# A change to a kernel

A Trainium2 kernel in raw Bass. Each change is traced through the code before it is run; then its result is given, and at the end why.

## The inputs

From the reference program:

~~~python
D_MODEL = 2048
BATCH = 1
SEQ = 256
DEPTH = 1
D_A = D_MODEL // 2
HEAD_SIZE = 64
N_HEADS_A = D_A // HEAD_SIZE
LORA_W = 64
LORA_A = 64
D_B = D_MODEL // 2
CONV_GROUPS = 16
CONV_WIDTH = 3
N_BRANCH = 2
RMS_EPS = 1e-6
GN_EPS = 64e-5
COLS_A = 3 * D_A + LORA_W + LORA_A
OFF_ZA = COLS_A
OFF_B = OFF_ZA + D_A
OFF_GATE = OFF_B + 4 * D_B
N_IN = OFF_GATE + N_BRANCH * D_MODEL
D_MIX = D_MODEL
D_HYENA = D_MIX // 2
D_ATTN = D_MIX - D_HYENA
N_DIFF_HEADS = 8
DIFF_HEAD_DIM = D_ATTN // (2 * N_DIFF_HEADS)
VAL_DIM = 2 * DIFF_HEAD_DIM
D_QK = 2 * N_DIFF_HEADS * DIFF_HEAD_DIM
D_IN = 3 * D_HYENA + 2 * D_QK + N_DIFF_HEADS * VAL_DIM
ROT_DIM = DIFF_HEAD_DIM // 4
ROPE_THETA = 500000.0
Q_BLOCK = 128
HYENA_ORDER = 2
SHORT_CONV = 3
FILTER_EMB = 33
FILTER_HIDDEN = 64
N_DIRS = 2
DECAY_TARGET = 1e-2
FAST_DECAY_PCT = 0.3
SLOW_DECAY_PCT = 1.5
MIN_DECAY = math.log(DECAY_TARGET) / SLOW_DECAY_PCT
MAX_DECAY = math.log(DECAY_TARGET) / FAST_DECAY_PCT
D_FF = 5632
LN_EPS = 1e-5
def setup_inputs(seed=0):
    out = dict(first_inputs(seed))
    for name, value in second_inputs(seed + 1).items():
        if name != "x":
            out[name + "_2"] = value
    return out
def setup_inputs(seed=0):
    import zlib
    import numpy as np
    out = dict(_drawn_inputs(seed))
    spreads = {}
    factors = {'ada_b': 3.705,
     'post_gain': 3.101,
     'w2': 3.316,
     'k_k': 8.0,
     'k_a': 3.841,
     'lnx_gain': 5.289,
     'lnx_bias': 8.0,
     'hyena_norm_g_2': 3.64,
     'lambda_q1_2': 4.078,
     'lambda_k1_2': 8.0,
     'lambda_k2_2': 8.0,
     'subln_g_2': 4.487,
     'ln2_b_2': 2.816,
     'ln3_b_2': 2.87}
    for name, (base, spread) in spreads.items():
        noise = np.random.default_rng([zlib.crc32(name.encode()), seed]).standard_normal(out[name].shape)
        drawn = base * np.exp(spread * noise) if base else spread * noise
        out[name] = __import__('jax').numpy.asarray(drawn.astype(out[name].dtype))
    for name, factor in factors.items():
        out[name] = (out[name] * factor).astype(out[name].dtype)
    return out
~~~

## The kernel

This version passes the check below. Parts that the changes do not touch are left out, as marked.

~~~python
from contextlib import ExitStack
import math
import numpy as np
import concourse.bass as bass
from concourse import mybir
F32 = mybir.dt.float32
F32R = mybir.dt.float32r
ALU = mybir.AluOpType
ACT = mybir.ActivationFunctionType
AX = mybir.AxisListType
ds = bass.ds
P = 128
T = 256
TT = T // P
D = 2048
KT = D // P
NB = 512
DA = 1024
HP = DA // P
LORA = 64
COLS_A = 3 * DA + 2 * LORA
OFF_ZA = COLS_A
OFF_B = OFF_ZA + DA
OFF_ZB = OFF_B + 3 * DA
OFF_GATE = OFF_B + 4 * DA
N_IN = OFF_GATE + 2 * D
# ... lines 27 to 29 left out
RMS_EPS = 1e-6
# ... lines 31 to 41 left out
H_LORA = 0
H_FIRST = H_LORA + 2
H_IN = H_FIRST + 16
IN_BLOCKS = (N_IN - 2 * LORA) // NB
H_PAB = H_IN + 8 * (IN_BLOCKS - 2)
# ... lines 47 to 55 left out
B_FIRST = 1
B_IN = B_FIRST + 2
B_PAB = B_IN + IN_BLOCKS - 2
B_OUT = B_PAB + 8
# ... lines 60 to 65 stand in the diff
B_FFN2 = B_OUT2 + 8
def build(nc, A, out):
    ctx = ExitStack()
    with ctx:
        def sb(name, shape, dt=F32):
            return ctx.enter_context(nc.sbuf_tensor(name, shape, dt))
        def sem(name):
            return ctx.enter_context(nc.semaphore(name))
# ... lines 74 to 81 left out
        ones = sb("ones", [P, P])
        small = sb("small", [P, 128])
        arena = sb("arena", [P, 25600])
        ps = ctx.enter_context(nc.psum_tensor("ps", [P, 8, NB], F32))
        def at(off, *dims):
            v = arena[:, off:off + math.prod(dims)]
            if len(dims) == 1:
                return v
            names = " ".join("abcd"[:len(dims)])
            return v.rearrange(f"p ({names}) -> p {names}", **dict(zip("abcd", dims)))
        def acc(block):
            b = 2 * (block % 2)
            return ps[:, b:b + 2, :]
        def tp(n):
            return ps[:, 4 + n, :]
        XRES = at(0, TT, D)
        SRC = at(4096, TT, D)
        SUM = at(8192, TT, D)
# ... lines 100 to 103 left out
        y_cat = nc.dram_tensor("y_cat", [T, D], F32).ap()
        filt = nc.dram_tensor("filt", [2, 2, P, 4 * NB], F32).ap()
        mod_gate = nc.dram_tensor("mod_gate", [1, D], F32).ap()
        hy_out = nc.dram_tensor("hy_out", [T, DA], F32).ap()
        def wait_alone(eng, semaphore, value):
            eng.wait_ge(s_ones, 1)
# ... lines 110 to 124 left out
        stg_ready = sem("stg_ready")
        stg_out = [sem(f"stg_out{n}") for n in range(2)]
        s_const = sem("s_const")
        s_rows = sem("s_rows")
# ... lines 129 to 134 stand in the diff
        mod_cols = sem("mod_cols")
        mod_row = sem("mod_row")
        mod_row_sb = sem("mod_row_sb")
        mod_stored = sem("mod_stored")
        mod_scale = sem("mod_scale")
        x_in = sem("x_in")
# ... lines 141 to 147 left out
        f_sd0 = sem("f_sd0")
# ... lines 149 to 151 left out
        f_st = sem("f_st")
        zero_rows = sem("zero_rows")
        zero_st = sem("zero_st")
        def load_chunk(sp, i, per, h, src):
            slot = h // 2 % 4
# ... lines 157 to 163 stand in the diff
            if h >= H_END:
                return
            slot = h // 2 % 4
            if h % 2 == 0:
# ... lines 168 to 170 left out
            act.activation(whi[:, h % 4, :], raw[:, slot, h % 2 * 2 * NB:(h % 2 + 1) * 2 * NB], ACT.Copy)\
               .then_inc(hi_ready, 1)
        def split_lo(dve, i, per, h):
            if h >= H_END:
                return
            dve.wait_ge(hi_ready, i * per + (h + 1))
            dve.tensor_tensor(wlo[:, h % 4, :], raw[:, h // 2 % 4, h % 2 * 2 * NB:(h % 2 + 1) * 2 * NB],
                              whi[:, h % 4, :].bitcast(F32), ALU.subtract).then_inc(lo_ready, 1)
        def products(pe, i, per, h, xh, xl, banks, first, last, cols=NB, part=None):
# ... lines 180 to 185 left out
            for k in ks:
                for t in range(TT):
                    ts = slice(t * P, (t + 1) * P)
                    dst = banks[:, t, 0:cols]
                    pe.matmul(dst, xh[:, k, ts], hi[:, k, :], start=first and k == 0, stop=False)
# ... lines 191 to 200 left out
        def transpose_group(pe, n, src, k):
            if n >= 4:
                pe.wait_ge(tp_lo, n - 3)
            for j in range(2):
                for t in range(TT):
                    mm = pe.transpose(tp(n % 4)[:, j * T + t * P:j * T + (t + 1) * P],
                                      src[:, t, (k + j) * P:(k + j + 1) * P], ident[:, :])
            mm.then_inc(tp_ready, 1)
        def take_hi(act, n, k):
            act.wait_ge(tp_ready, n + 1)
            act.activation(ahi[:, k:k + 2, :], tp(n % 4).rearrange("p (k t) -> p k t", k=2), ACT.Copy)\
# ... lines 212 to 216 left out
        G_H, G_Y, G_M, G_X1 = 0, 8, 16, 24
        G_FFN1 = 32
        G_X2 = G_FFN1 + 2 * FB
# ... lines 220 to 228 stand in the diff
        HFB = at(15360, 2, TT, NB)
        SD = at(17408, 2, TT, NB)
        KST = at(19456, 4, NB)
# ... lines 232 to 238 left out
        CACT = at(22664, 32)
        MODC = at(22696, 32)
        GROW = at(22728, 2048)
        HTMP = at(24776, 2, T)
        COEF = small[:, 0:32]
        STATS = small[:, 64:112].rearrange("p (t s v) -> p t s v", t=TT, s=4)
        MV = small[:, 112:116].rearrange("p (t v) -> p t v", t=TT)
        MSQ = small[:, 116:118]
        RSTD = small[:, 118:120]
        RTMP = small[:, 120:122]
        ada_w = A["ada_w"].rearrange("(k p) n -> p k n", p=P)
        w_in = A["w_in"].rearrange("(k p) n -> p k n", p=P)
        wk = {n: A[n].rearrange("(k p) n -> p k n", p=P) for n in
              ("p_a", "p_b", "w_out", "ffn1_w_gate_2", "ffn1_w_up_2", "ffn1_w_down_2", "w_in_2", "w_out_2",
               "ffn2_w_gate_2", "ffn2_w_up_2", "ffn2_w_down_2")}
        HY = 3 * DA
        block = ctx.enter_context(nc.Block())
        @block.sync
        def _(sp):
            sp.dma_start(ident[:, :], A["ident"]).then_inc(s_const, 16)
            sp.dma_start(ROWS[0:16, :], A["c"].rearrange("a (k p) -> (a k) p", p=P)).then_inc(s_rows, 16)
# ... lines 260 to 266 stand in the diff
                  .then_inc(ada_in[n % 4], 16)
            load_chunk(sp, 0, 0, H_LORA, w_in[:, :, 3 * DA:3 * DA + P])
            def load_block(i, per, h, w, col):
                for q in range(4):
                    load_chunk(sp, i, per, h + 2 * q, w[:, 4 * q:4 * q + 4, ds(col, NB)])
            for b in range(2):
                load_block(0, 0, H_FIRST + 8 * b, w_in, b * NB)
            with sp.Fori(0, 2) as i:
                for b in range(2):
                    load_block(i, 16, H_IN + 8 * b, w_in, i * (2 * NB) + (2 + b) * NB)
            with sp.Fori(0, 9) as i:
                for b in range(2):
                    load_block(i, 16, H_IN + 32 + 8 * b, w_in, i * (2 * NB) + (OFF_ZA + b * NB))
            with sp.Fori(0, 4) as i:
                for n, w in enumerate(("p_b", "p_a")):
                    for q in range(2):
                        load_chunk(sp, i, 8, H_PAB + 4 * n + 2 * q, wk[w][:, 4 * q:4 * q + 4, ds(i * NB, NB)])
            with sp.Fori(0, 2) as i:
                for b in range(2):
                    load_block(i, 16, H_OUT + 8 * b, wk["w_out"], i * (2 * NB) + b * NB)
            def load_ffn(h0, gate, up, down):
                load_block(0, 0, h0, wk[gate], 0)
                load_block(0, 0, h0 + 8, wk[up], 0)
                with sp.Fori(0, FB - 1) as i:
                    load_block(i, 24, h0 + 16, wk[gate], i * NB + NB)
                    load_block(i, 24, h0 + 24, wk[up], i * NB + NB)
                    for n in range(4):
                        load_chunk(sp, i, 24, h0 + 32 + 2 * n, wk[down][:, ds(i * 4, 4), n * NB:(n + 1) * NB])
                for n in range(4):
                    load_chunk(sp, 0, 0, h0 + 24 * FB - 8 + 2 * n,
                               wk[down][:, 4 * FB - 4:4 * FB, n * NB:(n + 1) * NB])
            load_ffn(H_FFN1, "ffn1_w_gate_2", "ffn1_w_up_2", "ffn1_w_down_2")
            with sp.Fori(0, 2) as i:
# ... lines 300 to 303 left out
            for part in range(2):
                with sp.Fori(0, 2) as i:
                    for b in range(2):
                        for q in range(2):
                            k = 8 * part + 4 * q
                            load_chunk(sp, i, 8, H_OUT2 + 16 * part + 4 * b + 2 * q,
                                       wk["w_out_2"][:, k:k + 4, ds(i * (2 * NB) + b * NB, NB)])
# ... lines 311 to 404 left out
        YB = at(22144, TT, DA)
        YA = at(4096, TT, DA)
# ... lines 407 to 409 left out
        GB = at(R5, 3, D)
# ... lines 411 to 413 left out
        NG = at(R5 + 4096, 2, D)
        AQ = at(8192, TT, DA)
        AK = at(10240, TT, DA)
        AV = SRC[:, :, DA:D]
# ... lines 418 to 424 left out
        HG = at(24576, DA)
# ... lines 426 to 434 left out
        AO2 = at(22528, TT, DA)
# ... lines 436 to 440 left out
        def _(pool):
            pool.memset(ones[:, :], 1.0).then_inc(s_ones, 1)
            for dst, src in ((ZT[0:33, :], A["hy_zt"]), (FW[0:33, 0, :], A["filt_w1_2"]),
                             (FW[0:64, 1, :], A["filt_w2_2"]), (FW[0:64, 2, :], A["filt_w3_2"]),
                             (FCOL[0:64, 0:4], A["filt_cols"]), (WOF[0:64, :], A["filt_w_out_2"]),
                             (FC, A["dft"][0].rearrange("(t p) f -> p t f", p=P)),
                             (FS, A["dft"][1].rearrange("(t p) f -> p t f", p=P)),
                             (BROW[0:1, :, :], A["hyena_bias_2"].rearrange("(a n) c -> a n c", a=1))):
                pool.dma_start(dst, src).then_inc(f_in, 16)
            for r in range(2):
# ... lines 451 to 456 stand in the diff
                    if u:
                        pool.wait_ge(f_sd0, u)
                    for d in range(2):
                        pool.dma_start(DEC[:, d], A["hy_decay"][d].rearrange("(t p) n -> p t n", p=P)
# ... lines 461 to 482 stand in the diff
            for a, w in enumerate((LIN[:, 0], LIN[:, 1])):
                pool.dma_start(w, tokens(proj1[2 - a:T + 2 - a, 3 * DA:3 * DA + P])).then_inc(w_lora, 16)
            pool.dma_start(MUL, A["mu_lora"].rearrange("a n -> (a n)").partition_broadcast(P)).then_inc(w_lora, 16)
            pool.dma_start(MASKS, A["masks"]).then_inc(w_kin, 16)
            def load_pair(i, p):
                for a, w in enumerate((CUR[p % 2], PRV[p % 2])):
                    for t in range(TT):
                        pool.dma_start(w[:, t], proj1[2 - a + t * P:2 - a + (t + 1) * P, 0:3 * DA]
                                       .rearrange("r (q n) -> r q n", q=3)[:, :, ds(i * (2 * P) + p * P, P)])\
                            .then_inc(w_in_s[p % 2], 16)
                pool.dma_start(PRM[p % 2], A["wkv_rows"][:, ds(i * (2 * P) + p * P, P)].partition_broadcast(P))\
                    .then_inc(w_in_s[p % 2], 16)
                pool.dma_start(WA[p % 2][0:LORA + 1], A["lora_w"].rearrange("a k n -> k a n")
                               [:, :, ds(i * (2 * P) + p * P, P)]).then_inc(w_in_s[p % 2], 16)
# ... lines 497 to 504 left out
            def load_conv(c, ns):
                def cols(back, off):
                    return tokens(proj1[2 - back:T + 2 - back, off + c * P:off + (c + 1) * P])
                for n in ns:
                    if n < 3:
                        pool.dma_start(CG[:, n], cols(n, OFF_B + DA)).then_inc(cv_in, 16)
                        pool.dma_start(HB[:, n], cols(n, OFF_B + 2 * DA)).then_inc(cv_in, 16)
                    else:
                        pool.dma_start(ZB, cols(0, OFF_ZB)).then_inc(cv_in, 16)
                        pool.dma_start(BG, cols(0, OFF_B)).then_inc(cv_in, 16)
                        pool.dma_start(CW, A["conv_w"][:, c * P:(c + 1) * P].partition_broadcast(P))\
                            .then_inc(cv_in, 16)
            def conv(c, step):
# ... lines 518 to 532 left out
                else:
# ... lines 534 to 537 left out
                    pool.dma_start(tokens(y_cat)[:, :, DA + c * P:DA + (c + 1) * P], CY).then_inc(cv_out, 16)
            def pair(i, p, c=None):
# ... lines 540 to 543 left out
                pool.dma_start(ZA, p1[:, :, ds(i * (2 * P) + (OFF_ZA + p * P), P)]).then_inc(w_za, 16)
                for lv in range(5):
# ... lines 546 to 552 left out
                    if lv == 2:
                        store_block(i, 2, 9 + 2 * p, B_IN + 6 + 2 * p,
                                    p1[:, :, ds(i * (4 * NB) + (OFF_ZA + (2 + 2 * p) * NB), NB)])
# ... lines 556 to 565 left out
                if not more:
                    pool.wait_ge(cv_out, 16 * 8)
                    pool.dma_start(YB, tokens(y_cat)[:, :, DA:D]).then_inc(yb_in, 16)
                wait_alone(pool, w_yo, i * 2 + (p + 2))
                pool.dma_start(tokens(y_cat)[:, :, ds(i * (2 * P) + p * P, P)],
                               YS.rearrange("p (t h) n -> p t (h n)", t=TT)).then_inc(w_st, 16)
                if c is not None and more:
                    load_conv(c + 2, range(4))
                store_block(i, 2, 10 + 2 * p, B_IN + 7 + 2 * p,
                            p1[:, :, ds(i * (4 * NB) + (OFF_ZA + (3 + 2 * p) * NB), NB)])
# ... lines 576 to 585 stand in the diff
            pool.wait_ge(stg_out[1], 16 * 8)
            pool.wait_ge(stg_out[0], 16 * 9)
            load_conv(0, range(4))
            for j in range(HP // 2, HP):
                pair(j // 2, j % 2, 2 * j - HP)
            pool.wait_ge(w_st, 16 * HP)
            pool.dma_start(YA, tokens(y_cat)[:, :, 0:DA]).then_inc(ya_in, 16)
            pool.wait_ge(stg_out[0], 16 * 13)
            pool.wait_ge(stg_out[1], 16 * 12)
            pool.sem_inc(m_done, 1)
            with pool.Fori(0, 4) as i:
                wait_alone(pool, m_done, i + 1)
# ... lines 598 to 604 stand in the diff
            def norm_rows(n, g, b):
                if n:
                    pool.wait_ge(x_done, 2 * n)
                for j, name in enumerate((g, b)):
                    pool.dma_start(NG[:, j], rows(A[name][0], P)).then_inc(n_bc, 16)
            pool.wait_ge(x1_done, 2)
            pool.memset(SUM, 0.0).then_inc(ff_zero, 1)
            norm_rows(0, "ln1_g_2", "ln1_b_2")
            p2 = tokens(proj2[1:T + 1, :])
            with pool.Fori(0, 2) as i:
                for b in range(2):
                    store_block(i, 1, 25 + b, B_IN2 + b, p2[:, :, ds(i * (2 * NB) + b * NB, NB)])
            def load_input(u):
                if u:
                    pool.wait_ge(hy_z, u)
                off = u % 3 * DA + u // 3 * NB
                pool.dma_start(HW, A["hyena_rows"][:, off:off + NB].partition_broadcast(P)).then_inc(hy_in, 16)
# ... lines 622 to 633 left out
            store_block(0, 0, 29, B_HY, p2[:, :, 4 * NB:5 * NB])
            pool.wait_ge(stg_out[1], 16 * (12 + 3))
            load_input(2)
            store_block(0, 0, 30, B_HY + 1, p2[:, :, 5 * NB:6 * NB])
            load_spectrum(0)
            pool.wait_ge(stg_out[0], 16 * (13 + 3))
            for n in range(4):
                pool.dma_start(TAB[:, n], A["dft"][n].rearrange("(t p) f -> p t f", p=P)).then_inc(hy_tab, 16)
            pool.dma_start(HG, rows(A["hyena_norm_g_2"][0], P)).then_inc(hy_tab, 16)
# ... lines 643 to 649 left out
            pool.dma_start(ROPE, A["rope"].rearrange("a (t p) f -> p a t f", p=P)).then_inc(at_in, 16)
            pool.dma_start(LAM, A["lambdas"].partition_broadcast(P)).then_inc(at_in, 16)
            pool.dma_start(SUBG, rows(A["subln_g_2"][0], P)).then_inc(at_in, 16)
# ... lines 653 to 655 left out
            pool.memset(SUM, 0.0).then_inc(ff_zero, 1)
# ... lines 657 to 661 left out
            for st, n in ((f_st, 64), (zero_rows, 64), (mod_stored, 16)):
                pool.wait_ge(st, n)
        @block.scalar
        def _(act):
            act.wait_ge(rows_t, 1)
            act.activation(CACT[:, 16:32], tp(0)[:, 0:16], ACT.Sigmoid).then_inc(c_sig, 1)
            for n in range(3):
                act.wait_ge(f_arg, n + 1)
                act.activation((H1, H2, H1)[n][0:64, :], KST[0:64, 0, 0:T], ACT.Sin).then_inc(f_sin, 1)
            for u in range(4):
                act.wait_ge(f_k, u + 1)
# ... lines 673 to 681 stand in the diff
                act.wait_ge(tp_ready, G_H + g + 1)
                for j in range(2):
                    k = 2 * g + j
# ... lines 685 to 687 left out
            def stage(i, per, h_end, s, blk, cols=NB):
# ... lines 689 to 691 left out
                act.activation(STG[:, s % 2, :, 0:cols], acc(blk)[:, :, 0:cols], ACT.Copy)\
# ... lines 693 to 699 left out
            for b in range(2):
                split_hi_block(0, 0, H_FIRST + 8 * b)
                stage(0, 0, H_FIRST + 8 * b + 8, 1 + b, B_FIRST + b)
            with act.Fori(0, 2) as i:
                for b in range(2):
                    split_hi_block(i, 16, H_IN + 8 * b)
                    stage(i, 16, H_IN + 8 * b + 8, 3 + b, B_IN + b)
# ... lines 707 to 712 stand in the diff
                    if b and q == 2:
                        act.wait_ge(w_lorat, 1)
                        act.activation(LORAW[0:LORA, :], tp(0)[0:LORA, 0:T], ACT.Copy).then_inc(w_loras, 1)
                        act.activation(LORAA[0:LORA, :], tp(1)[0:LORA, 0:T], ACT.Copy).then_inc(w_loras, 1)
                stage(0, 0, H_IN + 32 + 8 * b + 8, 7 + b, B_IN + 4 + b)
# ... lines 718 to 721 left out
            def pair(i, p, conv):
                h0, s0, blk = H_IN + 48 + 16 * p, 9 + 2 * p, B_IN + 6 + 2 * p
# ... lines 724 to 735 left out
                for t in range(TT):
                    act.wait_ge(w_t4p, i * 4 + (2 * p + t + 1))
                    act.activation(T4[:, t].rearrange("p a n -> p (a n)"), tp(2 + t), ACT.Copy).then_inc(w_t4, 1)
# ... lines 739 to 742 left out
                for lv in range(5):
# ... lines 744 to 746 left out
                    act.activation(UU.rearrange("p u n -> p (u n)"), tp(0), ACT.Copy).then_inc(w_ue, 1)
                    split(8 + lv)
                act.wait_ge(w_w1, i * 2 + (p + 1))
                act.activation(W1S.rearrange("p u n -> p (u n)"), tp(0)[:, 0:T], ACT.Copy)
                act.activation(AEF.rearrange("p t n -> p (t n)"), tp(1)[:, 0:T], ACT.Copy).then_inc(w_w1e, 1)
# ... lines 752 to 759 left out
                act.activation(YS.rearrange("p (t h) n -> p t h n", t=TT),
                               ps[:, 4:6, 0:P].rearrange("p h (t n) -> p t h n", t=TT), ACT.Copy)\
                   .then_inc(w_ye, 1)
                stage(i, 32, h0 + 16, s0 + 1, blk + 1)
            with act.Fori(0, HP // 4) as i:
                for p in range(2):
                    pair(i, p, False)
            with act.Fori(0, HP // 4) as i:
# ... lines 768 to 771 left out
            def gate_columns(i, first):
                for q in range(4):
                    split_hi(act, i, 8, H_PAB + q + 3)
                if first:
# ... lines 776 to 782 left out
            with act.Fori(1, 4) as i:
# ... lines 784 to 786 left out
            def sum_blocks(h, blk):
                with act.Fori(0, 2) as i:
                    for b in range(2):
                        split_hi_block(i, 16, h + 8 * b)
                        act.wait_ge(half_done, i * 16 + (h + 8 * b + 8))
                        act.activation(SUM[:, :, ds(i * (2 * NB) + b * NB, NB)], acc(blk + b), ACT.Copy)\
# ... lines 793 to 795 left out
            for t in range(TT):
                act.activation(SRC[:, t, :], SUM[:, t, :], ACT.Square, accum_out=MSQ[:, t:t + 1]).then_inc(o_sq, 1)
            for g in range(8):
                take_hi(act, G_X1 + g, 2 * g)
            def hidden_hi(i, g):
                for j in range(2):
                    act.wait_ge(tp_ready, i * 2 + (g + j + 1))
                    act.activation(ghi[:, 2 * j:2 * j + 2, :], tp(j).rearrange("p (k t) -> p k t", k=2), ACT.Copy)\
                       .then_inc(tp_hi, 1)
            def ffn(h0, blk, g0):
# ... lines 806 to 812 left out
                with act.Fori(0, FB - 1) as i:
# ... lines 814 to 820 left out
            with act.Fori(0, 2) as i:
# ... lines 822 to 827 left out
            for b in range(2, 8):
# ... lines 829 to 832 left out
                act.activation((AV, AQ, AK)[b // 2 - 1][:, :, b % 2 * NB:(b % 2 + 1) * NB], acc(B_HY + b), ACT.Copy)\
# ... lines 834 to 836 left out
            def splits(m, end):
                for h in range(m, end):
                    split_hi(act, 0, 0, H_OUT2 + h + 3)
            def upper_sum(n):
                act.wait_ge(half_done, H_OUT2 + 4 * n + 4)
                act.activation(SUM[:, :, n * NB:(n + 1) * NB], acc(B_OUT2 + n), ACT.Copy)\
# ... lines 843 to 846 left out
            for h in range(8):
                act.wait_ge(at_tp, h + 1)
                act.activation(QT[:, h, :], tp(h % 4)[:, 0:T], ACT.Copy)
                act.activation(KTT[:, h, :], tp(h % 4)[:, T:2 * T], ACT.Copy).then_inc(at_tps, 1)
# ... lines 851 to 865 left out
            for h in range(8):
                act.wait_ge(at_wt, h + 1)
                act.activation(WT2, tp(2).rearrange("p (k q) -> p k q", k=2), ACT.Copy).then_inc(at_wts, 1)
# ... lines 869 to 872 left out
                act.activation(AO[:, :, h * P:(h + 1) * P], tp(3)[:, 0:T].rearrange("p (t n) -> p t n", t=TT),
                               ACT.Copy).then_inc(at_oe, 1)
# ... lines 875 to 880 left out
            with act.Fori(0, 2) as i:
# ... lines 882 to 887 left out
        def _(pe):
# ... lines 889 to 892 left out
            pe.matmul(tp(1)[0:64, 0:T], FW[0:33, 0, :], ZT[0:33, :], start=True, stop=True).then_inc(f_mlp, 1)
            for n, src in ((1, H1), (2, H2)):
                pe.wait_ge(f_sin, n)
                pe.matmul(tp(1)[0:64, 0:T], FW[0:64, n, :], src[0:64, :], start=True, stop=True).then_inc(f_mlp, 1)
            pe.wait_ge(f_sin, 3)
            pe.wait_ge(c_act, 1)
            for u in range(4):
                cb, n = u // 2, u % 2
                if u:
                    pe.wait_ge(f_sd0, u)
                for d in range(2):
                    for t in range(TT):
                        col = n * 2 * DA + d * DA + cb * NB
                        mm = pe.matmul(ps[:, 2 * d + t, :], H1[0:64, t * P:(t + 1) * P], WOF[0:64, col:col + NB],
                                       start=True, stop=True)
                mm.then_inc(f_h, 1)
                pe.wait_ge(f_sd, 2 * u + 2)
                if u:
                    pe.wait_ge(f_ke, u)
                for part, tab in enumerate((FC, FS)):
                    for m in range(2):
                        for t in range(TT):
# ... lines 915 to 931 stand in the diff
            pe.wait_ge(tp_lo, G_H + 8)
            pe.wait_ge(mod_scale, 1)
            products(pe, 0, 0, 0, ahi[:, 0:8, :], alo[:, 0:8, :], acc(B_LORA), True, False, P)
            products(pe, 0, 0, 1, ahi[:, 8:16, :], alo[:, 8:16, :], acc(B_LORA), False, True, P)
            for b in range(2):
                block_2048(pe, 0, 0, H_FIRST + 8 * b, 0, B_FIRST + b)
            with pe.Fori(0, 2) as i:
                for b in range(2):
                    block_2048(pe, i, 16, H_IN + 8 * b, 2, B_IN + b)
            for b in range(2):
                pe.wait_ge(acc_free[(B_IN + b) % 2], (B_IN + 4 + b) // 2)
# ... lines 943 to 949 stand in the diff
                            mm = pe.transpose(tp(1)[0:LORA, t * P:(t + 1) * P], LIN[:, 0, t, LORA:P], ident[:, :])
                        mm.then_inc(w_lorat, 1)
            pe.wait_ge(w_loras, 3)
            pe.wait_ge(w_kin, 16)
            with pe.Fori(0, HP // 2) as i:
                for p in range(2):
                    h0, blk, V = H_IN + 48 + 16 * p, B_IN + 6 + 2 * p, CUR[p][:, :, 2, :]
# ... lines 957 to 962 left out
                    def parts(n, end):
                        for m in range(n, end):
# ... lines 965 to 1087 left out
            with pe.Fori(1, 4) as i:
# ... lines 1089 to 1094 left out
            with pe.Fori(0, 2) as i:
# ... lines 1096 to 1101 left out
            def ffn(h0, blk, g0):
# ... lines 1103 to 1122 left out
                with pe.Fori(0, FB - 1) as i:
# ... lines 1124 to 1133 left out
            with pe.Fori(0, 2) as i:
                for b in range(2):
                    block_2048(pe, i, 16, H_IN2 + 8 * b, 2, B_IN2 + b)
            def halves(n, end):
                for m in range(n, end):
# ... lines 1139 to 1171 left out
            def upper(n, end):
                for m in range(n, end):
# ... lines 1174 to 1180 left out
            for h in range(8):
                if h >= 4:
                    pe.wait_ge(at_tps, h - 3)
                for n, src in enumerate((AQ, AK)):
                    for t in range(TT):
                        mm = pe.transpose(tp(h % 4)[:, n * T + t * P:n * T + (t + 1) * P],
                                          src[:, t, h * P:(h + 1) * P], ident[:, :])
# ... lines 1188 to 1223 left out
            with pe.Fori(0, 2) as i:
# ... lines 1225 to 1236 left out
        def _(dve):
            def bcl(ap, n):
                return ap.unsqueeze(2).to_broadcast([ap.shape[0], ap.shape[1], n])
            def rsqrt(dst, src, tmp):
                dve.tensor_scalar(tmp.bitcast(mybir.dt.int32), src.bitcast(mybir.dt.int32), 1, None,
                                  ALU.logical_shift_right)
                dve.drain()
                dve.tensor_scalar(dst.bitcast(mybir.dt.int32), tmp.bitcast(mybir.dt.int32), -1.0, 1597463007.0,
                                  ALU.mult, ALU.add)
                dve.drain()
                for _ in range(3):
                    dve.tensor_tensor(tmp, dst, dst, ALU.mult)
                    dve.drain()
                    dve.tensor_tensor(tmp, tmp, src, ALU.mult)
                    dve.drain()
                    dve.tensor_scalar(tmp, tmp, -0.5, 1.5, ALU.mult, ALU.add)
                    dve.drain()
                    dve.tensor_tensor(dst, dst, tmp, ALU.mult)
                    dve.drain()
# ... lines 1256 to 1259 left out
            dve.tensor_tensor(CACT[:, 0:16], COLS[:, 0:16], CACT[:, 16:32], ALU.mult).then_inc(c_act, 1)
            dve.drain()
            def ada(n):
                k, part = n % 16, ADA[:, n // 16 * D:(n // 16 + 1) * D]
                dve.wait_ge(ada_in[n % 4], 16 * (n // 4 + 1))
                if k == 0:
                    dve.tensor_scalar(part, raw[:, n % 4, :], CACT[:, 0:1], None, ALU.mult).then_inc(ada_done, 1)
                else:
                    dve.scalar_tensor_tensor(part, raw[:, n % 4, :], CACT[:, k:k + 1], part, ALU.mult, ALU.add)\
                       .then_inc(ada_done, 1)
# ... lines 1270 to 1285 left out
            def filter_unit(u):
                cb, n = u // 2, u % 2
                dve.wait_ge(f_h, u + 1)
                dve.wait_ge(f_dec, 32 * (cb + 1))
                dve.tensor_tensor(HFB, ps[:, 0:4, :].rearrange("p (d t) n -> p d t n", d=2), DEC, ALU.mult)\
                   .then_inc(f_sd0, 1)
                dve.drain()
                row = HFB[0:1, 0, 0, :]
                dve.tensor_tensor(row, row, BROW[0:1, n, cb * NB:(cb + 1) * NB], ALU.add)
                dve.drain()
                if u:
# ... lines 1297 to 1330 stand in the diff
                split_lo(dve, 0, 0, h)
            for g in range(8):
                dve.wait_ge(tp_hi, G_H + g + 1)
# ... lines 1334 to 1340 left out
                dve.drain()
            def split_lo_block(i, per, h):
                for q in range(8):
# ... lines 1344 to 1354 stand in the diff
            dve.tensor_tensor(LIN[:, 1], LIN[:, 1], LIN[:, 0], ALU.subtract)
            dve.memset(ST[:, 0, :], 0.0)
            dve.memset(LORAW[LORA:LORA + 1, :], 1.0)
# ... lines 1358 to 1362 left out
            for q in range(11, 21):
                split_lo(dve, 0, 0, H_IN + 32 + q)
# ... lines 1365 to 1371 left out
            def norm_keys(i, p):
# ... lines 1373 to 1381 left out
                rsqrt(WST[:, 4:8], WST[:, 0:4], small[:, 64:68])
            def pair(i, p, more):
                h0 = H_IN + 48 + 16 * p
                R, K, V = (CUR[p][:, :, n, :] for n in range(3))
                prm = PRM[p]
                def split(q):
                    split_lo(dve, i, 32, h0 + q + 2)
# ... lines 1389 to 1417 left out
                for t in range(TT):
                    dve.wait_ge(w_gram, i * 4 + (2 * p + t + 1))
                    dve.tensor_tensor(GR[:, 2 * t:2 * t + 2].rearrange("p u g n -> p u (g n)"), ps[:, 4:6, :],
                                      bc(MASKS[:, 0:4, :].rearrange("p g n -> p (g n)"), 2), ALU.mult)
                    dve.tensor_tensor(MM[:, 2 * t:2 * t + 2, :], ps[:, 6:8, t * P:(t + 1) * P], bc(MASKS[:, 4, :], 2),
# ... lines 1423 to 1438 left out
                for c in range(NCH - 1):
# ... lines 1440 to 1452 left out
                    dve.tensor_tensor(SA[rs, 2 * t:2 * t + 2, :], SA[rs, 2 * t:2 * t + 2, :], ps[rs, 4:6, 0:64],
# ... lines 1454 to 1478 left out
                rsqrt(WST[:, 16:20], WST[:, 12:16], small[:, 68:72])
# ... lines 1480 to 1495 left out
            with dve.Fori(0, HP // 2 - 1) as i:
# ... lines 1497 to 1500 left out
            def gated(i, first):
                for q in range(2 if first else 0, 4):
                    split_lo(dve, i, 8, H_PAB + q + 2)
                if first:
# ... lines 1505 to 1509 left out
                for q in range(4, 8):
                    split_lo(dve, i, 8, H_PAB + q + 2)
# ... lines 1512 to 1514 left out
                dve.tensor_tensor(SRC[:, :, ds(i * NB, NB)], MT, MU, ALU.add).then_inc(m_done, 1)
                dve.drain()
            gated(0, True)
            with dve.Fori(1, 4) as i:
# ... lines 1519 to 1521 left out
            with dve.Fori(0, 2) as i:
                for b in range(2):
                    split_lo_block(i, 16, H_OUT + 8 * b)
# ... lines 1525 to 1530 left out
            dve.tensor_scalar(MSQ, MSQ, 1.0 / D, RMS_EPS, ALU.mult, ALU.add)
            dve.drain()
            rsqrt(RSTD, MSQ, RTMP)
            for t in range(TT):
                dve.scalar_tensor_tensor(SUM[:, t, :], SUM[:, t, :], RSTD[:, t:t + 1], GB[:, 0], ALU.mult, ALU.mult)
                dve.drain()
                dve.tensor_tensor(XRES[:, t, :], XRES[:, t, :], SUM[:, t, :], ALU.add).then_inc(x1_done, 1)
# ... lines 1538 to 1611 left out
            def hyena_unit(u, m0):
# ... lines 1613 to 1629 left out
                dve.tensor_tensor(dst, ps[:, 4:6, :], HZ[:, 1 + u % 2], ALU.mult).then_inc(hy_y, 1)
# ... lines 1631 to 1766 left out
    before = same & (p[:, None] < p[None, :])
# ... lines 1768 to 1811 left out
~~~

## The check

Each version is built for the chip and then run in the instruction-level simulator with its race detector on. The run must end, and the outputs must be finite and agree with the reference within bounds. A version can fail by a data race, a semaphore race, a deadlock, NaN or inf, wrong values, a read of memory that it has not written, or a refusal by the build. The simulator fills memory that was never written with NaN and refuses most reads of bytes that still belong to an earlier tile.

## Change 1, to the kernel above

~~~diff
--- before.py
+++ after.py
@@ -60,6 +60,8 @@
 B_FFN1 = B_OUT + 4
 B_IN2 = B_FFN1 + FB * 6
 B_HY = B_IN2 + 4
+GATE_TILES = (0, 1), (2, 3), (4, 5, 6), (7, 8, 9), (10, 11, 12), (13, 14, 15)
+GATE_AFTER = (3, 7), (2, 6), (1, 4, 7), (1, 4, 7), (1, 4, 7), (1, 4, 7)
 HY_PARTS = 5, 11, 18, 32, 38, 45
 HY_UNITS = 21, 27, 48, 54
 B_OUT2 = B_IN2 + D_IN // NB
@@ -129,6 +131,8 @@
         s_ones = sem("s_ones")
         ada_in = [sem(f"ada_in{n}") for n in range(4)]
         ada_done = sem("ada_done")
+        gate_w_in = [sem(f"gate_w_in{n}") for n in range(2)]
+        gate_done = sem("gate_done")
         rows_t = sem("rows_t")
         c_sig = sem("c_sig")
         c_act = sem("c_act")
@@ -157,7 +161,7 @@
             if h >= 8:
                 sp.wait_ge(lo_ready, i * per + (h - 8 + 2))
             else:
-                sp.wait_ge(ada_done, 44 + h // 2 + 1)
+                sp.wait_ge(ada_done, 28 + h // 2 + 1)
             dst = raw[:, slot, :].rearrange("p (k n) -> p k n", n=src.shape[-1])
             sp.dma_start(dst, src).then_inc(raw_in[slot], 16)
         def split_hi(act, i, per, h):
@@ -220,9 +224,11 @@
         G_Y2 = G_X2 + 8
         G_X3 = G_Y2 + 8
         G_FFN2 = G_X3 + 8
-        ADA = at(0, 3 * D)
-        WOF = at(6144, 4 * DA)
-        DEC = at(10240, 2, TT, NB)
+        ADA = at(0, 2 * D)
+        WOF = at(4096, 4 * DA)
+        DEC = at(22728, 2, TT, NB)
+        ADAG = at(19456, D)
+        GW = [at(n * D, D) for n in range(2)]
         BROW = at(12288, 2, DA)
         FC = at(14336, TT, T)
         FS = at(14848, TT, T)
@@ -260,7 +266,7 @@
             sp.dma_start(ROWS[16:32, :], A["pre_gain"].rearrange("a (k p) -> (a k) p", p=P)).then_inc(s_rows, 16)
             sp.dma_start(ROWS[32:64, :], A["ada_b"][:, 0:2 * D].rearrange("a (k p) -> (a k) p", p=P))\
               .then_inc(s_rows, 16)
-            for n in range(48):
+            for n in range(32):
                 if n >= 4:
                     sp.wait_ge(ada_done, n - 3)
                 sp.dma_start(raw[:, n % 4, :], ada_w[:, n % 16, n // 16 * D:(n // 16 + 1) * D])\
@@ -451,6 +457,8 @@
                 pool.dma_start(proj1[r:r + 1, 0:OFF_ZB], A["zeros"][:, 0:OFF_ZB]).then_inc(zero_rows, 16)
             for r in (0, T + 1):
                 pool.dma_start(proj2[r:r + 1, 0:HY], A["zeros"][:, 0:HY]).then_inc(zero_rows, 16)
+            for t in range(TT):
+                pool.dma_start(SUM[:, t, :], A["x"][0, t * P:(t + 1) * P, :]).then_inc(x_in, 16)
             for u in range(4):
                 cb, n = u // 2, u % 2
                 if n == 0:
@@ -461,22 +469,21 @@
                                        [:, :, cb * NB:(cb + 1) * NB]).then_inc(f_dec, 16)
                 pool.wait_ge(f_ke, u + 1)
                 pool.dma_start(filt[n, cb], KST).then_inc(f_st, 16)
-            pool.wait_ge(f_sd0, 4)
-            for t in range(TT):
-                pool.dma_start(SUM[:, t, :], A["x"][0, t * P:(t + 1) * P, :]).then_inc(x_in, 16)
-            pool.wait_ge(mod_row_sb, 1)
-            pool.dma_start(mod_gate, GROW[0:1, :]).then_inc(mod_stored, 16)
             def store_block(i, per2, s, blk, dst):
                 wait_alone(pool, acc_free[blk % 2], i * per2 + (blk // 2 + 1))
                 pool.dma_start(dst, STG[:, s % 2, :, 0:dst.shape[-1]]).then_inc(stg_out[s % 2], 16)
             p1 = tokens(proj1[2:T + 2, :])
             store_block(0, 0, 0, B_LORA, p1[:, :, 3 * DA:3 * DA + P])
-            for b in range(2):
+            pool.wait_ge(f_st, 64)
+            pool.wait_ge(mod_cols, 1)
+            for b in range(6):
+                for k in GATE_TILES[b]:
+                    if k >= 2:
+                        pool.wait_ge(gate_done, k - 1)
+                    pool.dma_start(GW[k % 2], ada_w[:, k, 2 * D:3 * D]).then_inc(gate_w_in[k % 2], 16)
                 store_block(0, 0, 1 + b, B_FIRST + b, p1[:, :, b * NB:(b + 1) * NB])
-            with pool.Fori(0, 2) as i:
-                for b in range(2):
-                    store_block(i, 1, 3 + b, B_IN + b, p1[:, :, ds(i * (2 * NB) + (2 + b) * NB, NB)])
             pool.sem_inc(w_yo, 1)
+            pool.wait_ge(gate_done, 16)
             pool.wait_ge(stg_out[0], 16 * 4)
             pool.wait_ge(stg_out[1], 16 * 3)
             pool.wait_ge(zero_rows, 64)
@@ -576,10 +583,13 @@
                 wait_alone(pool, w_st, i * 32 + (16 * p + 16))
             load_pair(0, 0)
             mix_pair(0, 0)
+            pool.wait_ge(mod_row_sb, 1)
+            pool.dma_start(mod_gate, GROW[0:1, :]).then_inc(mod_stored, 16)
             for b in range(2):
                 store_block(0, 0, 7 + b, B_IN + 4 + b, p1[:, :, OFF_ZA + b * NB:OFF_ZA + (b + 1) * NB])
             pool.wait_ge(stg_out[1], 16 * 4)
             pool.wait_ge(stg_out[0], 16 * 5)
+            pool.wait_ge(mod_stored, 16)
             with pool.Fori(0, HP // 4) as i:
                 for p in range(2):
                     pair(i, p)
@@ -598,7 +608,6 @@
                 for n in range(2):
                     pool.dma_start(GA[:, n], p1[:, :, ds(i * NB + (OFF_GATE + n * D), NB)]).then_inc(ga_in, 16)
             pool.wait_ge(m_done, 5)
-            pool.wait_ge(mod_stored, 16)
             for n, src in enumerate((mod_gate[0], A["ada_b"][0, 2 * D:3 * D], A["post_gain"][0])):
                 pool.dma_start(GB[:, n], rows(src, P)).then_inc(o_bc, 16)
             pool.dma_start(XRES, tokens(A["x"][0])).then_inc(o_bc, 16)
@@ -673,9 +682,6 @@
                 if u:
                     act.wait_ge(f_st, 16 * u)
                 act.activation(KST, ps[:, 4:8, :], ACT.Copy).then_inc(f_ke, 1)
-            act.wait_ge(mod_row, 1)
-            act.activation(GROW[0:1, :].rearrange("p (a n) -> p a n", a=4), ps[0:1, 4:8, :], ACT.Copy)\
-               .then_inc(mod_row_sb, 1)
             for h in range(3):
                 split_hi(act, 0, 0, h)
             for g in range(8):
@@ -707,6 +713,10 @@
             for b in range(2):
                 for q in range(8):
                     split_hi(act, 0, 0, H_IN + 32 + 8 * b + q + 3)
+                    if b == 0 and q == 4:
+                        act.wait_ge(mod_row, 1)
+                        act.activation(GROW[0:1, :].rearrange("p (a n) -> p a n", a=4), ps[0:1, 4:8, :], ACT.Copy)\
+                           .then_inc(mod_row_sb, 1)
                     if b and q == 0:
                         act.wait_ge(w_prep, 1)
                         act.activation(LIN[:, 0, :, 0:LORA], LIN[:, 0, :, 0:LORA], ACT.Tanh).then_inc(w_prep, 1)
@@ -915,17 +925,12 @@
                             mm = pe.matmul(tp(2 * part + m), tab[:, t, m * P:(m + 1) * P], SD[:, part, t, :],
                                            start=t == 0, stop=t == 1)
                 mm.then_inc(f_k, 1)
-            pe.wait_ge(ada_done, 48)
+            pe.wait_ge(ada_done, 32)
             pe.wait_ge(s_ones, 1)
             for j in range(32):
                 mm = pe.matmul(ps[:, 0, j:j + 1], ADA[:, j * P:(j + 1) * P], ones[:, 0:1], start=True, stop=True)
             mm.then_inc(mod_cols, 1)
             pe.wait_ge(f_ke, 4)
-            for n in range(4):
-                mm = pe.matmul(ps[0:1, 4 + n, :], ones[:, 0:1], ADA[:, 2 * D + n * NB:2 * D + (n + 1) * NB],
-                               start=True, stop=True)
-            mm.then_inc(mod_row, 1)
-            pe.wait_ge(mod_row_sb, 1)
             pe.wait_ge(x_norm, 2)
             for g in range(8):
                 transpose_group(pe, G_H + g, SRC, 2 * g)
@@ -943,7 +948,14 @@
                 for q in range(8):
                     products(pe, 0, 0, H_IN + 32 + 8 * b + q, ahi[:, 2 * q:2 * q + 2, :], alo[:, 2 * q:2 * q + 2, :],
                              acc(B_IN + b), q == 0, q == 7)
+                    if b == 0 and q == 3:
+                        pe.wait_ge(gate_done, 16)
+                        for n in range(4):
+                            mm = pe.matmul(ps[0:1, 4 + n, :], ones[:, 0:1], ADAG[:, n * NB:(n + 1) * NB],
+                                           start=True, stop=True)
+                        mm.then_inc(mod_row, 1)
                     if b and q == 1:
+                        pe.wait_ge(mod_row_sb, 1)
                         pe.wait_ge(w_prep, 2)
                         for t in range(TT):
                             pe.transpose(tp(0)[0:LORA, t * P:(t + 1) * P], LIN[:, 0, t, 0:LORA], ident[:, :])
@@ -1297,34 +1309,43 @@
                     dve.wait_ge(f_k, u)
                 dve.tensor_tensor(SD[:, 0], HFB[:, 0], HFB[:, 1], ALU.add).then_inc(f_sd, 1)
                 dve.tensor_tensor(SD[:, 1], HFB[:, 0], HFB[:, 1], ALU.subtract).then_inc(f_sd, 1)
-            for n in range(48):
+            def stats(src, t):
+                for s in range(4):
+                    dve.bn_stats(STATS[:, t, s, :], src[:, t, s * NB:(s + 1) * NB])
+                dve.drain()
+                return dve.bn_aggr(MV[:, t, :], STATS[:, t])
+            def x_statistics():
+                dve.wait_ge(x_in, 32)
+                for t in range(TT):
+                    stats(SUM, t)
+                dve.drain()
+                dve.tensor_tensor(MSQ, MV[:, :, 0], MV[:, :, 0], ALU.mult)
+                dve.drain()
+                dve.tensor_tensor(MSQ, MSQ, MV[:, :, 1], ALU.add)
+                dve.drain()
+                dve.tensor_scalar(MSQ, MSQ, RMS_EPS, None, ALU.add)
+                dve.drain()
+                rsqrt(RSTD, MSQ, RTMP)
+            def gate_tile(k):
+                dve.wait_ge(gate_w_in[k % 2], 16 * (k // 2 + 1))
+                if k == 0:
+                    dve.tensor_scalar(ADAG, GW[0], CACT[:, 0:1], None, ALU.mult).then_inc(gate_done, 1)
+                else:
+                    dve.scalar_tensor_tensor(ADAG, GW[k % 2], CACT[:, k:k + 1], ADAG, ALU.mult, ALU.add)\
+                       .then_inc(gate_done, 1)
+            for n in range(32):
                 ada(n)
                 if n in (2, 5, 8):
                     sine_argument((n - 2) // 3)
-                if n in (12, 20, 28, 36):
-                    filter_unit((n - 12) // 8)
-            dve.wait_ge(x_in, 32)
-            def stats(src, t):
-                for s in range(4):
-                    dve.bn_stats(STATS[:, t, s, :], src[:, t, s * NB:(s + 1) * NB])
-                dve.drain()
-                return dve.bn_aggr(MV[:, t, :], STATS[:, t])
-            for t in range(TT):
-                stats(SUM, t)
-            dve.drain()
-            dve.tensor_tensor(MSQ, MV[:, :, 0], MV[:, :, 0], ALU.mult)
-            dve.drain()
-            dve.tensor_tensor(MSQ, MSQ, MV[:, :, 1], ALU.add)
-            dve.drain()
-            dve.tensor_scalar(MSQ, MSQ, RMS_EPS, None, ALU.add)
-            dve.drain()
-            rsqrt(RSTD, MSQ, RTMP)
+                if n in (11, 15, 19, 23):
+                    filter_unit((n - 11) // 4)
+                if n == 26:
+                    x_statistics()
             dve.wait_ge(mod_cols, 1)
             dve.tensor_tensor(MODC, ps[:, 0, 0:32], COLS[:, 32:64], ALU.add)
             dve.drain()
             dve.scalar_tensor_tensor(COEF[:, 0:16], MODC[:, 16:32], 1.0, COLS[:, 16:32], ALU.add, ALU.mult)
             dve.tensor_copy(COEF[:, 16:32], MODC[:, 0:16]).then_inc(mod_scale, 1)
-            dve.wait_ge(mod_row, 1)
             for t in range(TT):
                 dve.tensor_scalar(SRC[:, t, :], SUM[:, t, :], RSTD[:, t:t + 1], None, ALU.mult).then_inc(x_norm, 1)
             for h in range(2):
@@ -1344,11 +1365,11 @@
                     split_lo(dve, i, per, h + q + 2)
             split_lo(dve, 0, 0, 2)
             split_lo(dve, 0, 0, 3)
-            for b in range(2):
-                split_lo_block(0, 0, H_FIRST + 8 * b)
-            with dve.Fori(0, 2) as i:
-                for b in range(2):
-                    split_lo_block(i, 16, H_IN + 8 * b)
+            for b in range(6):
+                for q in range(8):
+                    split_lo(dve, 0, 0, H_FIRST + 8 * b + q + 2)
+                    if q in GATE_AFTER[b]:
+                        gate_tile(GATE_TILES[b][GATE_AFTER[b].index(q)])
             split_lo_block(0, 0, H_IN + 32)
             split_lo(dve, 0, 0, H_IN + 42)
             dve.wait_ge(w_lora, 48)
~~~

### Trace

1. Hunks in order.
 - Constants: GATE_TILES and GATE_AFTER hold 16 tile numbers and the split positions.
 - Semaphores: gate_w_in[0..1] and gate_done.
 - load_chunk: threshold 44 becomes 28.
 - Arena: ADA shrinks, WOF and DEC move, ADAG and GW are new.
 - SP: 48 ada loads become 32.
 - Pool: x load moves earlier; the mod_gate store moves later; six stores are unrolled with gate loads; a gate_done wait is added; mod_stored is waited earlier.
 - ACT: the GROW evacuation moves to H_IN+32, b=0, q=4.
 - PE: the mod_row matmuls move to b=0, q=3; the mod_row_sb wait moves to b=1, q=1.
 - DVE: x_statistics and gate_tile are added, the ada loop is shortened, filter units come earlier, splits are unrolled.

2. Arena in words. ADA 0–4096, WOF 4096–8192, SUM (x) 8192–12288, BROW 12288–14336, FC and FS to 15360, HFB to 17408, SD to 19456, KST 19456–21504. CACT is 22664–22696, MODC to 22728, and DEC is now 22728–24776, exactly GROW's range. ADAG is KST's range, GW is ADA's range. WOF ends where SUM begins, so the early x load meets no visible earlier owner; `x_in` still reaches 32. HTMP starts at 24776, where DEC ends.

3. Can gate data overwrite live filter data? Pool issues `pool.wait_ge(f_st, 64)` and `pool.wait_ge(mod_cols, 1)` before the first GW load. mod_cols comes after the 32 matmuls that read ADA, so GW is free. DVE writes ADAG only after gate_w_in, hence after all four KST stores landed. GROW is written after mod_row, which follows gate_done 16; the DEC readers came earlier on DVE, before any gate tile. These reuses are closed.

4. SRC lies at 4096–8192, now WOF's range. DVE writes SRC after `dve.wait_ge(mod_cols, 1)`; PE issued the WOF matmuls before the mod_cols matmuls, and the Trainium skill's TensorE page says matmuls complete in program order. The removed `mod_row` wait protected SRC from the old ADA part at 4096–6144, which no longer exists. Closed.

5. Raw slots. ada(n) uses slot n%4; the last four are n=28..31. load_chunk for h=0 waits 29, for h=6 waits 32. ada(28) is increment 29 and ada(31) is 32, so each slot is free. PE waits 32. Closed.

6. Filter timing. sine_argument runs at n=2, 5, 8; unit 0 at n=11 waits f_h 1, which needs f_sin 3 and c_act. Units come at 11, 15, 19, 23. Unit 2 needs f_dec 64; Pool loads that after f_sd0 2 and after f_ke 2, which unit 1 enables. No cycle. x_statistics at n=26 runs after unit 3 and drains each dependent step; `stats` remains defined for later use.

7. Gate loads and stores by hand.
 - b=0: tiles 0 and 1 without wait, then block 1's store waits acc_free[1]≥1. DVE runs tile 0 after q=3 and tile 1 after q=7; both loads are already issued.
 - b=1: tile 2 waits gate_done≥1, tile 3 waits ≥2. Both come from b=0.
 - b=2: tile 4 waits 3, tile 5 waits 4, tile 6 waits 5. Tile 4 is consumed after q=1, split H_FIRST+19. On the printed dependencies this needs stage s=2, whose STG slot was freed by the LoRA store, not this block's store.
 - b=5: tile 13 waits 12, tile 14 waits 13, tile 15 waits 14. Tile 13 runs after split H_IN+27; ACT reaches that after s=5, whose slot was released by the b=2 store of s=3.
 Slot k%2 is overwritten only after tile k-2's read is counted: k=15 needs 14 increments, tiles 0..13. gate_w_in reaches 16*(k//2+1), and a slot has only one load in flight. No deadlock or premature reuse appears.

8. Unrolled stores: blocks 1..6 wait acc_free thresholds 1, 2, 2, 3, 3, 4, as the old loop did at i=0,1. Slots (1+b)%2 and columns b*NB match. stg_out[0] totals 4 and stg_out[1] totals 3. Splits run H_FIRST+2 to H_FIRST+49 = H_IN+33, then `split_lo_block(0, 0, H_IN + 32)` continues at H_IN+34. No gap.

9. Is ADAG safely accumulated? gate_tile(k) reads what gate_tile(k-1) wrote, and no `drain` is printed. The load wait proves only tile k-2 done, so no semaphore covers the adjacent pair. Between two tiles lie three or four split_lo instructions: q=3 to q=7 gives four, q=7 to b=1 q=2 gives three. The Trainium skill's VectorE page reports stale same-engine reads only without an intervening op, and says one intervening DVE op removes them. Each split_lo is a real DVE operation. It also says a read-after-write is not made safe by the pipeline flush alone, so this is a remaining detector risk. The printed body of `ada` has the same form with nothing between; line 1270 is left out, so whether a drain follows it cannot be said.

10. PSUM banks 4–7 for mod_row: PE passed `tp_lo` G_H+8 before LoRA, so the transposes are consumed. The in-projection accumulates in banks 0–3. ACT reads banks 4–7 after mod_row, and PE's next printed use of tp(0), tp(1) waits mod_row_sb. The row output on partition 0 with start=True uses the former operand forms and one bank per matmul. Closed.

11. Progress at mod_row. PE waits gate_done 16 at H_IN+35's end; DVE finishes tile 15 after split H_IN+33, which needs no later product. ACT waits mod_row after hi of H_IN+39; that slot needs H_IN+35's products, issued before the mod_row matmuls. No cycle.

12. Later arena owners. LIN and the first pair loads come after gate_done 16, so GW and CACT's gate reads are done. ADAG is still read by PE until mod_row and GROW by the store until mod_stored. The WKV buffer offsets are left out, so overlap of LIN, CUR or PRV with 19456–21504 cannot be tested. Pool waits mod_stored before its own first `pair`, which covers GROW for whatever Pool gates there. STG's placement is left out too.

13. mod_gate: the store waits mod_row_sb, then mod_stored 16 is waited long before the GB read. The second wait removed near m_done is therefore covered. Closed.

14. Weighing: counts, slots, banks and progress all close. The riskiest new access is ADAG's in-place accumulation, closed on the VectorE page's account by the split_lo instructions between tiles; next comes ADAG against unseen WKV buffers. Neither shows a certain failure, so a pass is forecast, with a data race as the main alternative.

Verdict before the run: it passes the check (chance of passing: 66 in 100).

### Result

The version failed with a data race.

~~~text
RaceCondition: Single-core race (core 0)
READ(arena) without proper synchronization with prior op WRITE(arena) which is DVE instruction #133, but this READ is only synchronized with DVE instructions through #132.
Prior Instruction I-9669 : DVE TensorScalarPtr wait:S[gate_w_in0]>=16 out=[dt.float32@arena_set+19456:[[25600, 128], [1, 2048]]] in=[dt.float32@arena_set:[[25600, 128], [1, 2048]], dt.float32@arena_set+22664:[[25600, 128], [1, 1]]] op0=AluOpType.mult reverse0=False op1=AluOpType.bypass reverse1=False apply_transpose=False is_tensor_scalar_addr=False is_scalar_tensor_tensor=False is_tensor_tensor_scan=False negate_second_output=False  update:S[gate_done]++1
Current Instruction I-9679 : DVE TensorScalarPtr wait:S[gate_w_in1]>=16 out=[dt.float32@arena_set+19456:[[25600, 128], [1, 2048]]] in=[dt.float32@arena_set+2048:[[25600, 128], [1, 2048]], dt.float32@arena_set+22665:[[25600, 128], [1, 1]], dt.float32@arena_set+19456:[[25600, 128], [1, 2048]]] op0=AluOpType.mult reverse0=False op1=AluOpType.add reverse1=False apply_transpose=False is_tensor_scalar_addr=False is_scalar_tensor_tensor=True is_tensor_tensor_scan=False negate_second_output=False  update:S[gate_done]++1
~~~

## Trying a fix

Step 9: tile 0 (I-9669, DVE #133) writes `ADAG` at 19456 and tile 1 (I-9679) reads it, synchronised only through #132. The intervening `split_lo` operations do not count as ordering. A `dve.drain()` ending `gate_tile` covers all fifteen adjacent pairs.

~~~diff
--- before.py
+++ after.py
@@ -1334,4 +1334,5 @@
                     dve.scalar_tensor_tensor(ADAG, GW[k % 2], CACT[:, k:k + 1], ADAG, ALU.mult, ALU.add)\
                        .then_inc(gate_done, 1)
+                dve.drain()
             for n in range(32):
                 ada(n)
~~~

The drain stands after both branches, so each tile's write of `ADAG` has completed before the next tile reads it, as for the other drained chains on DVE. It alters no semaphore count and waits on no other engine, so it adds no cycle. The remaining risk is a fault that the first message hid: the early WKV loads, whose offsets are left out, may overlap `ADAG` before PE reads it, or `GROW` before its store. Chance of passing: 77 in 100.

The patched version passed the check.

The run confirms that the `dve.drain()` ending `gate_tile` orders each write of `ADAG` before the next tile's read; the patched version was not run on a chip. It cures the fault and keeps the whole change. It gives up the chance for following splits to start before a tile's write has finished. The drain after tile 15 serves no adjacent pair. The run reported none of the overlaps that the forecast feared in left-out lines.

## Why change 1 failed

The deciding rule is the message's: on VectorE, a read of bytes that an earlier VectorE instruction wrote needs explicit synchronization, and queue order is not that. The Trainium skill's PSUM page says a drain waits for the engine to go fully idle. Before the change, of the buffers printed, `KST` held these bytes; the row was accumulated in `ADA`, and whether a drain followed there rests on a left-out line.

On a chip. The VectorE page reports stale reads between consecutive DVE operations and says one intervening operation removes them. Four stand here, so harm is unlikely; this exact pair was not run on a chip. That measurement is narrower than the detector's demand.

The trace in hindsight. Step 9 found the place, then left it as "a remaining detector risk", and step 14 weighed it as "closed ... by the split_lo instructions". The printed kernel pointed the other way: `rsqrt` puts `dve.drain()` between dependent DVE operations, and so does the change's own `x_statistics`.

Step 9 also miscounted. With `(1, 4, 7)`, the gap from q=7 to the next block's q=1 holds two splits, so "three or four" is false for later blocks.

The comparison with `ada` settled nothing, since the line after its printed body is left out. Step 12's doubt about unseen WKV buffers named no fault that a run reported: the patched version passed with those placements untouched.

To carry over. When a change makes a VectorE instruction read bytes that an earlier VectorE instruction wrote, as an in-place accumulation does, check for a drain or a wait that covers that write. Unrelated operations between the two may suffice on the chip by the VectorE page's measurement, but they did not satisfy this race detector.
